# A change to a kernel

A Trainium2 kernel in raw Bass. Each change is traced through the code before it is run; then its result is given, and at the end why.

## The inputs

From the reference program:

~~~python
D_MODEL = 1024
BATCH = 1
SEQ = 512
DEPTH = 2
N_META = 16
N_A_LAYERS = DEPTH // 2
N_B_LAYERS = DEPTH - N_A_LAYERS
CONV_WIDTH = 31
HEAD_DIM = 64
N_HEADS = D_MODEL // HEAD_DIM
N_KV_HEADS = 4
Q_PER_KV = N_HEADS // N_KV_HEADS
WINDOW = 128
BLOCK = 128
D_FF = -(-8 * D_MODEL // (3 * 256)) * 256
NORM_EPS = 1e-6
NEG_INF = -1e30
kernel_name = "yoco_conformer_swa_sink_hybrid"
_drawn_inputs = setup_inputs
def setup_inputs(seed: int = 0) -> dict:
    key = jax.random.key(seed)
    ks = jax.random.split(key, 21)
    out_scale = (2 * DEPTH) ** -0.5
    kvd = 2 * N_KV_HEADS * HEAD_DIM
    qd = N_HEADS * HEAD_DIM
    def nrm(k, shape, scale):
        return jax.random.normal(k, shape, jnp.float32) * scale
    def gain(k, shape):
        return 1.0 + nrm(k, shape, 0.02)
    return {
        "x": nrm(ks[0], (BATCH, SEQ, D_MODEL), 1.0),
        "meta_tokens": nrm(ks[1], (N_META, D_MODEL), 1.0),
        "norm_mix": gain(ks[2], (DEPTH, D_MODEL)),
        "norm_ffn": gain(ks[3], (DEPTH, D_MODEL)),
        "conv_w_in": nrm(ks[4], (N_A_LAYERS, D_MODEL, 2 * D_MODEL), D_MODEL ** -0.5),
        "conv_b_in": nrm(ks[5], (N_A_LAYERS, 2 * D_MODEL), 0.02),
        "conv_dw": nrm(ks[6], (N_A_LAYERS, CONV_WIDTH, D_MODEL), CONV_WIDTH ** -0.5),
        "conv_ln_g": gain(ks[7], (N_A_LAYERS, D_MODEL)),
        "conv_ln_b": nrm(ks[8], (N_A_LAYERS, D_MODEL), 0.02),
        "conv_w_out": nrm(ks[9], (N_A_LAYERS, D_MODEL, D_MODEL), D_MODEL ** -0.5 * out_scale),
        "conv_b_out": nrm(ks[10], (N_A_LAYERS, D_MODEL), 0.02),
        "kv_norm": gain(ks[11], (D_MODEL,)),
        "w_kv": nrm(ks[12], (D_MODEL, kvd), D_MODEL ** -0.5),
        "k_norm": gain(ks[13], (HEAD_DIM,)),
        "w_q": nrm(ks[14], (N_B_LAYERS, D_MODEL, qd), D_MODEL ** -0.5),
        "q_norm": gain(ks[15], (N_B_LAYERS, HEAD_DIM)),
        "attn_sinks": nrm(ks[16], (N_B_LAYERS, N_HEADS), 0.5),
        "w_o": nrm(ks[17], (N_B_LAYERS, qd, D_MODEL), qd ** -0.5 * out_scale),
        "ffn_w_gate": nrm(ks[18], (DEPTH, D_MODEL, D_FF), D_MODEL ** -0.5),
        "ffn_w_up": nrm(ks[19], (DEPTH, D_MODEL, D_FF), D_MODEL ** -0.5),
        "ffn_w_down": nrm(ks[20], (DEPTH, D_FF, D_MODEL), D_FF ** -0.5 * out_scale),
    }
def setup_inputs(seed=0):
    import zlib
    import numpy as np
    out = dict(_drawn_inputs(seed))
    spreads = {}
    factors = {'norm_mix': 7.891,
     'norm_ffn': 5.262,
     'conv_b_in': 7.614,
     'conv_ln_g': 7.497,
     'conv_ln_b': 8.0,
     'kv_norm': 8.0,
     'k_norm': 8.0,
     'q_norm': 8.0,
     'attn_sinks': 8.0}
    for name, (base, spread) in spreads.items():
        noise = np.random.default_rng([zlib.crc32(name.encode()), seed]).standard_normal(out[name].shape)
        drawn = base * np.exp(spread * noise) if base else spread * noise
        out[name] = __import__('jax').numpy.asarray(drawn.astype(out[name].dtype))
    for name, factor in factors.items():
        out[name] = (out[name] * factor).astype(out[name].dtype)
    return out
~~~

## The kernel

This version passes the check below. Parts that the changes do not touch are left out, as marked.

~~~python
from contextlib import ExitStack
import concourse.bass as bass
from concourse import mybir
F32 = mybir.dt.float32
F32R = mybir.dt.float32r
ACT = mybir.ActivationFunctionType
ALU = mybir.AluOpType
AX_X = mybir.AxisListType.X
P = 128
EPS = 1e-6
# ... lines 11 to 17 stand in the diff
                 conv_w_out, conv_b_out, kv_norm, w_kv, k_norm, w_q, q_norm, attn_sinks, w_o,
                 ffn_w_gate, ffn_w_up, ffn_w_down, out):
    _, SEQ, D = x.shape
    META = meta_tokens.shape[0]
    T = META + SEQ
    KT = D // P
    HALF = T // 2
# ... lines 25 to 31 stand in the diff
    PER = HEADS // GROUPS
    PAIRS = GROUPS // 2
    KV = GROUPS * DH
    FT = ffn_w_gate.shape[2] // P
    FH = [12, FT - 12]
    PARTS = [6, 5]
    assert (D, T, DH, TILES, GROUPS, PER, FT) == (1024, 528, 64, 4, 4, 4, 22)
    q = 0
    Q_IN = q; q += 2 * KT // SLOTS
# ... lines 41 to 59 left out
            O_O = o; o += KT
        for s in range(2):
            O_GU[L][s] = o; o += 2 * FH[s]
            O_DN[L][s] = o; o += KT
    G0 = [[0, FH[0]], [FT, FT + FH[0]]]
    R_MIX0, R_MEAN, R_VAR, R_FFN0, R_MIX1, R_FFN1 = range(6)
# ... lines 66 to 72 stand in the diff
    at = 0
    for name, n in (("mix0", KT), ("mix1", KT), ("ffn0", KT), ("ffn1", KT), ("b_in", 2 * KT), ("ln_g", KT),
                    ("ln_b", KT), ("b_out", KT), ("kv", KT)):
        rows[name] = at
        at += n
    NROWS = at
    units = [(a, b, i) for a in range(PAIRS) for b in range(2) for i in range(TILES)]
# ... lines 80 to 86 left out
    WINDOW_AT = [0, 0, P, 2 * P + META]
# ... lines 88 to 91 left out
    with ctx:
        def sb(name, shape, dt, where=ctx):
            return where.enter_context(nc.sbuf_tensor(name, shape, dt))
        def sem(name):
            return ctx.enter_context(nc.semaphore(name))
        h = sb("h", [P, KT, T], F32)
        act_hi = sb("act_hi", [P, KT, T], F32R)
# ... lines 99 to 102 left out
        tmp = sb("tmp", [P, 4, T], F32)
        sq = sb("sq", [P, 2, T], F32)
        acc = sb("acc", [P, T], F32)
        rb = sb("rb", [P, T], F32)
        ident = sb("ident", [P, P], F32)
# ... lines 108 to 116 left out
        rms_tok = sb("rms_tok", [P, 1 + TILES], F32)
        rk = sb("rk", [P, 5, (1 + TILES) * GROUPS], F32)
        rq = sb("rq", [P, 5, 2 * PER * TILES], F32)
        rqs = sb("rqs", [P, PAIRS, PER, TILES, 2], F32)
        smx = sb("smx", [P, BUFS, 8, PER], F32)
        sden = sb("sden", [P, BUFS, PER], F32)
        with ExitStack() as region:
            conv = sb("conv", [P, KT, T], F32, region)
            dw = sb("dw", [P, KT, 32], F32, region)
            dw_hi = sb("dw_hi", [P, KT, 32], F32R, region)
            dw_lo = sb("dw_lo", [P, KT, 32], F32R, region)
            apad = sb("apad", [P, PAD + T], F32, region)
            with ExitStack() as early:
                x_tok = sb("x_tok", [P, TILES, D], F32, early)
                meta_tok = sb("meta_tok", [META, D], F32, early)
                par_rows = sb("par_rows", [NROWS, P], F32, early)
                dw_rows = sb("dw_rows", [TAPS, D], F32, early)
            with ExitStack() as early:
                a_hi = sb("a_hi", [P, 2, PAD + T], F32R, early)
# ... lines 136 to 141 stand in the diff
            ln_lo = sb("ln_lo", [P, KT, T], F32R, region)
        with ExitStack() as region:
            hid_hi = sb("hid_hi", [P, FH[0], T], F32R, region)
            hid_lo = sb("hid_lo", [P, FH[0], T], F32R, region)
        with ExitStack() as region:
            q1 = sb("q1", [P, PER, SEQ], F32, region)
            kt = sb("kt", [P, PAIRS, KEYS], F32, region)
            v_hi = sb("v_hi", [P, 1 + TILES, KV], F32R, region)
            v_lo = sb("v_lo", [P, 1 + TILES, KV], F32R, region)
            with ExitStack() as early:
                q0 = sb("q0", [P, PER, SEQ], F32, early)
            o1_lo = sb("o1_lo", [P, PER, SEQ], F32R, region)
            with ExitStack() as early:
                kx = sb("kx", [P, 1 + TILES, KV], F32, early)
                kva_hi = sb("kva_hi", [P, 3, KT, P], F32R, early)
                kva_lo = sb("kva_lo", [P, 3, KT, P], F32R, early)
                kva = sb("kva", [P, 3, KT, P], F32, early)
# ... lines 159 to 164 left out
        ps = ctx.enter_context(nc.psum_tensor("ps", [P, 8, 512], F32))
        par_in, sink_in, dwr_in = sem("par_in"), sem("sink_in"), sem("dwr_in")
        x_in = [sem(f"x_in{i}") for i in range(1 + TILES)]
        landed = [sem(f"landed{c}") for c in range(SLOTS)]
        landed2 = [sem(f"landed_second_half{c}") for c in range(SLOTS)]
        hi_done, lo_done, used = sem("w_hi_done"), sem("w_lo_done"), sem("w_used")
        consts, zeroed = sem("consts"), sem("acc_zeroed")
        turned, turned_out = sem("turned"), sem("turned_out")
        dw_split = sem("dw_split")
        sq_done, acc_added = sem("sq_done"), sem("acc_added")
        ahi_done, alo_done = sem("act_hi_done"), sem("act_lo_done")
        st_ready, st_step, st_root = sem("st_ready"), sem("st_step"), sem("st_root")
        var_summed, tok_ready, tok_done = sem("var_summed"), sem("rms_tok_ready"), sem("rms_tok_done")
# ... lines 178 to 184 stand in the diff
                                                     sem("hid_lo_done"))
        kva_done, kvahi_done, kvalo_done, kv_ready = sem("kva_done"), sem("kva_hi"), sem("kva_lo"), sem("kv_ready")
        vhi_done, kx_done, ksq_done, k_step, k_sqrt = (sem("v_hi_done"), sem("kx_done"), sem("ksq_done"),
                                                      sem("k_step"), sem("k_sqrt"))
        kt_ready, kt_done = sem("kt_ready"), sem("kt_done")
        q_out, qsq_done, qss_ready = sem("q_out"), sem("qsq_done"), sem("q_sums")
        rq_step, rq_sqrt = sem("rq_step"), sem("rq_sqrt")
        s_ready, s_read, m_step, p_exp, p_step, p_norm = (sem("s_ready"), sem("s_read"), sem("m_step"), sem("p_exp"),
                                                         sem("p_step"), sem("p_norm"))
        pt_ready, ptm_done, pthi_done, ptlo_done, pv_ready = (sem("pt_ready"), sem("pt_meta_done"), sem("pt_hi_done"),
                                                             sem("pt_lo_done"), sem("pv_ready"))
        ohi_done, olo_done = sem("o_hi_done"), sem("o_lo_done")
        outT_ready, out_sb, out_sent = sem("out_turned"), sem("out_copied"), [sem("out_sent0"), sem("out_sent1")]
        v_low, gqk_done = sem("v_low_done"), sem("gqk_done")
# ... lines 199 to 204 stand in the diff
        def slot_bank(o):
            return 2 * (o % 2)
        def pair_view(bank, cols=None):
            return ps[:, bank:bank + 2, 0:HALF]
        def two(ap):
            return ap.rearrange("p (b n) -> p b n", b=2)
        def quad_loop(eng, start, count, body):
            body(start, True)
            if count > 1:
                with eng.Fori(start + 1, start + count) as qd:
                    body(qd, False)
# ... lines 216 to 227 left out
        def _(sp):
# ... lines 229 to 233 left out
            def load(qd, c, src, k):
                if not (isinstance(qd, int) and qd == 0):
                    sp.wait_ge(lo_done, n_of(qd, c) - SLOTS + 1)
                sp.dma_start(raw[:, c, 0:k * P].rearrange("p (k n) -> p k n", k=k), src).then_inc(landed[c], 16)
            w_in = conv_w_in[0].rearrange("(k p) n -> p k n", p=P)
            def conv_in(qd, first):
                for c in range(SLOTS):
                    ct = (qd - Q_IN) * 2 + c // 2
                    col = col_of(ct + (KT if c % 2 == 0 else 0))
                    load(qd, c, w_in[:, :, bass.ds(col, P)], KT)
# ... lines 244 to 266 left out
            def load_q(a):
                for r in range(PER):
                    sp.wait_ge(lo_done, n_of((Q_Q0, Q_Q1)[a], r) - SLOTS + 1)
                    dst = raw[:, r, :].rearrange("p (k n) -> p k n", k=KT)
# ... lines 271 to 281 left out
            for m in range(KT):
                c = m % 4
                sp.wait_ge(lo_done, n_of(Q_O + m // 4, c) - SLOTS + 1)
                for b in range(2):
                    for a in range(PAIRS):
                        dst = raw[b * DH:(b + 1) * DH, c, a * PER * P:(a + 1) * PER * P]
# ... lines 288 to 292 left out
        def _(act):
# ... lines 294 to 303 left out
            def hi(qd, c):
# ... lines 305 to 315 left out
                act.activation(w_hi[:, c, :], raw[:, c, :], ACT.Copy).then_inc(hi_done, 1)
            def square(r, k, src, ready, count):
                act.wait_ge(ready, count)
                if k >= 2 and r == R_VAR:
                    act.wait_ge(var_summed, k - 1)
                elif k >= 2:
                    act.wait_ge(acc_added, ADDED[r] + k - 1)
                return act.activation(sq[:, k % 2, :], src, ACT.Square).then_inc(sq_done, 1)
            def prep(r, k, gain, ready, count):
                square(r, k, h[:, k, :], ready, count)
                act.activation(act_hi[:, k, :], h[:, k, :], ACT.Copy,
                               scale=par[:, rows[gain] + k:rows[gain] + k + 1]).then_inc(ahi_done, 1)
            def stat_root(r):
                act.wait_ge(st_step, steps_before(r) + 1)
                act.activation(tmp[:, 3, :], tmp[:, 2, :], ACT.Ln).then_inc(st_root, 1)
                act.wait_ge(st_root, 2 * roots_before(r) + 1)
                act.activation(rb[:, :], tmp[:, 3, :], ACT.Exp, scale=-0.5).then_inc(st_root, 1)
            for c in range(LAG_HI):
                hi(0, c)
            act.wait_ge(turned_out, 2)
            act.activation(dw_hi[:, :, 0:TAPS], dw[:, :, 0:TAPS], ACT.Copy).then_inc(dw_split, 1)
            act.wait_ge(turned_out, 2 + 1 + 2 * TILES)
            for k in range(KT):
# ... lines 339 to 350 stand in the diff
                    act.activation(tmp[:, 1, :], tmp[:, 0, :], ACT.Sigmoid,
# ... lines 352 to 360 stand in the diff
            stat_root(R_VAR)
            for k in range(KT):
                act.wait_ge(ln_mul, k + 1)
                if k >= 2:
                    act.wait_ge(lnlo_done, k - 1)
                act.activation(tmp[:, k % 2, :], conv[:, k, :], ACT.Silu,
                               scale=par[:, rows["ln_g"] + k:rows["ln_g"] + k + 1],
                               bias=par[:, rows["ln_b"] + k:rows["ln_b"] + k + 1]).then_inc(ln_silu, 1)
                act.wait_ge(ln_silu, k + 1)
                act.activation(ln_hi[:, k, :], tmp[:, k % 2, :], ACT.Copy).then_inc(lnhi_done, 1)
            for m in range(KT):
                hi(Q_CO, m + LAG_HI)
                prep(R_FFN0, m, "ffn0", slot_free, O_CO + m + 1)
            stat_root(R_FFN0)
            def ffn(L, s, gain, round_):
                N = T if L == 0 else SEQ
                def hid_hi_of(qd, e):
# ... lines 378 to 380 left out
                    act.activation(hid_hi[:, bass.ds(fi, 1), 0:N], tmp[:, 3:4, 0:N], ACT.Copy)\
                       .then_inc(hidhi_done, 1)
                def gu(qd, first):
                    for e in range(2):
# ... lines 385 to 390 left out
                        act.activation(tmp[:, 1, 0:N], tmp[:, 0, 0:N], ACT.Silu).then_inc(silu_done, 1)
# ... lines 392 to 396 left out
                def dn(qd, first):
                    for e in range(2):
# ... lines 399 to 401 left out
                        if s == 1 and L == 0:
                            act.wait_ge(slot_free, O_DN[L][s] + m + 1)
                            if not (first):
                                act.wait_ge(acc_added, ADDED[round_] + m - 1)
                            act.activation(sq[:, e, :], h[:, bass.ds(m, 1), :].rearrange("p a t -> p (a t)"),
                                           ACT.Square).then_inc(sq_done, 1)
                            act.activation(act_hi[:, bass.ds(m, 1), :], h[:, bass.ds(m, 1), :], ACT.Copy,
                                           scale=par[:, bass.ds(rows[gain] + m, 1)]).then_inc(ahi_done, 1)
                        if s == 1 and L == 1 and not (first and e == 0):
                            send(qd, e - 1, first)
                def send(qd, e, first):
# ... lines 413 to 417 left out
                    act.activation(tmp[:, 2 + z, 0:SEQ], ps[:, 4 + z, :], ACT.Copy).then_inc(out_sb, 1)
# ... lines 419 to 433 left out
            def q_tile(j):
# ... lines 435 to 437 left out
                act.activation(sq[:, j % 2, 0:SEQ], q_of(j // PER)[:, j % PER, :], ACT.Square).then_inc(qsq_done, 1)
            def kv_high(t):
# ... lines 440 to 442 left out
                act.activation(kva_hi[:, t % 3], kva[:, t % 3], ACT.Copy).then_inc(kvahi_done, 1)
            def v_high(t):
# ... lines 445 to 450 left out
                act.activation(v_hi[:, t, :], ps[:, 4 + t % 3, KV:2 * KV], ACT.Copy,
                               scale=rms_tok[:, t:t + 1]).then_inc(vhi_done, 1)
# ... lines 453 to 473 left out
            act.wait_ge(kx_done, 1 + TILES)
            act.activation(tmp2k, kx[:, :, :].rearrange("p t n -> p (t n)"), ACT.Square).then_inc(ksq_done, 1)
# ... lines 476 to 480 left out
            def exps(u):
# ... lines 482 to 484 left out
                for r in range(PER):
                    act.activation(s_sb[:, w, r, 0:n], s_sb[:, w, r, 0:n], ACT.Exp, bias=smx[:, w, 3, r:r + 1],
                                   scale=rqs[:, a, r, i, b:b + 1], accum_out=smx[:, w, 6, r:r + 1]).then_inc(p_exp, 1)
                act.activation(smx[:, w, 5, :], smx[:, w, 4, :], ACT.Exp).then_inc(p_exp, 1)
            def pt_high(u):
# ... lines 490 to 493 left out
                act.activation(pt_hi[:, u % 2, 1, :], ps[:, 5, :], ACT.Copy).then_inc(pthi_done, 1)
                if i > 0:
                    act.activation(pt_hi[:, u % 2, 0, :], ps[:, 4, :], ACT.Copy).then_inc(pthi_done, 1)
                act.activation(sq[0:META, u % 2, 0:PER * P], ps[0:META, 6, :], ACT.Copy).then_inc(ptm_done, 1)
            def o_high(u):
# ... lines 499 to 501 left out
                act.activation((o0_hi, o1_hi)[a][rowsel, :, i * P:(i + 1) * P],
                               ps[rowsel, 7, :].rearrange("p (r n) -> p r n", r=PER), ACT.Copy).then_inc(ohi_done, 1)
# ... lines 504 to 527 left out
        def _(pool):
            pool.memset(ident[:, :], 0.0).then_inc(consts, 1)
# ... lines 530 to 533 left out
            pool.memset(apad[:, 0:PAD], 0.0).then_inc(consts, 1)
            pool.wait_ge(consts, 6)
            pool.affine_select(out=ident[:, :], in_=ident[:, :], compare_op=ALU.not_equal, fill=1.0, base=0,
# ... lines 537 to 542 left out
            for m_, at_ in ((mask_a, 0), (mask_b, META)):
                pool.affine_select(out=m_[:, at_:at_ + P], in_=m_[:, at_:at_ + P], compare_op=ALU.is_ge, fill=NEG,
                                   base=-1, pattern=[[1, P]], channel_multiplier=-1).then_inc(consts, 1)
            for m_, at_ in ((mask_a, P + META), (mask_b, META + P)):
                pool.affine_select(out=m_[:, at_:at_ + P], in_=m_[:, at_:at_ + P], compare_op=ALU.is_ge, fill=NEG,
                                   base=0, pattern=[[-1, P]], channel_multiplier=1).then_inc(consts, 1)
            def lo(qd, c):
                qd, c = (qd + c // SLOTS, c % SLOTS)
                if isinstance(qd, int) and qd >= QUADS:
                    return
                pool.wait_ge(hi_done, n_of(qd, c) + 1)
# ... lines 554 to 593 stand in the diff
                add_square(R_FFN0, m)
            zero(R_MIX1)
            def ffn(L, s, round_):
                N = T if L == 0 else SEQ
                def gu(qd, first):
                    for e in range(2):
                        fi = (qd - Q_GU[L][s]) * 2 + e
                        g = G0[L][s] + fi
                        lo(qd, 2 * e + LAG_LO)
                        lo(qd, 2 * e + 1 + LAG_LO)
                        pool.wait_ge(silu_done, g + 1)
                        pool.wait_ge(slot_free, O_GU[L][s] + 2 * fi + 2)
                        if not (isinstance(g, int) and g == 0):
                            pool.wait_ge(hidlo_done, g)
                        pool.tensor_tensor(tmp[:, 3, 0:N], tmp[:, 1, 0:N], tmp[:, 2, 0:N], ALU.mult)\
                            .then_inc(p_done, 1)
                quad_loop(pool, Q_GU[L][s], FH[s] // 2, gu)
                def dn(qd, first):
                    for e in range(2):
                        m = (qd - Q_DN[L][s]) * 2 + e
                        lo(qd, 2 * e + LAG_LO)
                        lo(qd, 2 * e + 1 + LAG_LO)
                        if L == 0 and s == 1:
                            add(round_, m, sq[:, e, :], sq_done, 8 * SQ0[round_] + m + 1)
# ... lines 618 to 643 left out
        def _(dve):
            dve.wait_ge(turned, 1)
            dve.tensor_copy(par[:, :], ps[:, 4, 0:NROWS]).then_inc(turned_out, 1)
            dve.wait_ge(turned, 2)
            dve.tensor_copy(dw[:, :, 0:TAPS], ps[:, 5, 0:KT * 32].rearrange("p (k w) -> p k w", w=32)[:, :, 0:TAPS])\
               .then_inc(turned_out, 1)
            dve.wait_ge(turned, 3)
            dve.tensor_copy(h[:, :, 0:META], ps[:, 0, 0:KT * META].rearrange("p (k n) -> p k n", k=KT))\
               .then_inc(turned_out, 1)
            for g in range(2 * TILES):
                i, kh = g // 2, g % 2
                dve.wait_ge(turned, 4 + g)
                dve.tensor_copy(h[:, 4 * kh:4 * kh + 4, META + i * P:META + (i + 1) * P],
                                ps[:, (g + 1) % 4, :].rearrange("p (k n) -> p k n", k=4)).then_inc(turned_out, 1)
            dve.wait_ge(dw_split, 1)
            dve.tensor_tensor(dw_lo[:, :, 0:TAPS], dw[:, :, 0:TAPS], dw_hi[:, :, 0:TAPS].bitcast(F32), ALU.subtract)\
               .then_inc(dw_split, 1)
# ... lines 661 to 666 left out
            def newton(s, step, base, sqrt_sem, sqrt_count, ms, sd, r, t, res, last=None):
# ... lines 668 to 670 left out
                dve.tensor_tensor(t, r, r, ALU.mult).then_inc(step, 1)
                dve.wait_ge(step, base + 2)
                dve.tensor_tensor(t, t, ms, ALU.mult).then_inc(step, 1)
                dve.wait_ge(step, base + 3)
                dve.tensor_scalar(t, t, -0.5, 1.5, ALU.mult, ALU.add).then_inc(step, 1)
                dve.wait_ge(step, base + 4)
                dve.tensor_tensor(res, r, t, ALU.mult).then_inc(step, 1)
            def stats(r):
                b0 = steps_before(r)
                ms, sd = tmp[:, 2, :], tmp[:, 3, :]
                dve.wait_ge(st_ready, r + 1)
                dve.tensor_scalar(two(ms), pair_view(SUM_BANK[r]), 1.0 / D, EPS, ALU.mult, ALU.add)\
                   .then_inc(st_step, 1)
                dve.wait_ge(st_root, 2 * roots_before(r) + 2)
                dve.tensor_tensor(sd, ms, rb[:, :], ALU.mult).then_inc(st_step, 1)
                dve.wait_ge(st_step, b0 + 2)
                dve.scalar_tensor_tensor(out=sd, in0=sd, scalar=-0.5, in1=rb[:, :], op0=ALU.mult, op1=ALU.mult)\
                   .then_inc(st_step, 1)
                dve.wait_ge(st_step, b0 + 3)
                dve.scalar_tensor_tensor(out=rb[:, :], in0=sd, scalar=1.5, in1=rb[:, :], op0=ALU.add, op1=ALU.mult)\
                   .then_inc(st_step, 1)
# ... lines 692 to 698 stand in the diff
                for e in range(2):
                    ct = (qd - Q_IN) * 2 + e
                    prime = first and e == 0
                    dve.wait_ge(used, 2 * ct + 1)
                    if not prime:
                        dve.wait_ge(sig_done, ct)
                    dve.tensor_tensor(two(tmp[:, 0, :]), pair_view(6 if first and e == 1 else 0), rb2, ALU.mult)\
                       .then_inc(slot_free, 1)
                    dve.wait_ge(used, 2 * ct + 2)
                    if not prime:
                        dve.wait_ge(a_done, ct)
                    dve.tensor_tensor(two(tmp[:, 2, :]), pair_view(2), rb2, ALU.mult).then_inc(slot_free, 1)
# ... lines 711 to 717 stand in the diff
                    dve.wait_ge(a_done, ct + 1)
                    def tap(w):
# ... lines 720 to 725 stand in the diff
                            dve.scalar_tensor_tensor(out=dst[:, :], in0=apad[:, w:w + T], scalar=tapw,
                                                     in1=dst[:, :], op0=ALU.mult, op1=ALU.add).then_inc(tap_done, 1)
                    for w in range(4):
                        tap(w)
                    dve.wait_ge(cahi_done, ct + 1)
                    dve.tensor_tensor(a_lo[:, e, :], apad[:, :], a_hi[:, e, :].bitcast(F32), ALU.subtract)\
                       .then_inc(calo_done, 1)
                    for w in range(4, DVE_TAPS):
                        tap(w)
                    dve.wait_ge(taps_pe, ct + 1)
# ... lines 736 to 743 stand in the diff
            for k in range(KT):
                dve.scalar_tensor_tensor(out=two(conv[:, k, :]), in0=pair_view(6), scalar=-1.0 / D,
                                         in1=two(conv[:, k, :]), op0=ALU.mult, op1=ALU.add).then_inc(cc_done, 1)
            dve.wait_ge(cc_done, KT)
            stats(R_VAR)
            def ln_low(k):
                dve.wait_ge(lnhi_done, k + 1)
                dve.tensor_tensor(ln_lo[:, k, :], tmp[:, k % 2, :], ln_hi[:, k, :].bitcast(F32), ALU.subtract)\
                   .then_inc(lnlo_done, 1)
            for k in range(KT):
                dve.tensor_tensor(conv[:, k, :], conv[:, k, :], rb[:, :], ALU.mult).then_inc(ln_mul, 1)
# ... lines 755 to 759 left out
            for m in range(KT):
                dve.wait_ge(used, n_of(Q_CO, m) + 1)
                dve.scalar_tensor_tensor(out=two(h[:, m, :]), in0=pair_view(slot_bank(O_CO + m)),
                                         scalar=par[:, rows["b_out"] + m:rows["b_out"] + m + 1], in1=two(h[:, m, :]),
                                         op0=ALU.add, op1=ALU.add).then_inc(slot_free, 1)
                if m >= 1:
                    prep(R_FFN0, m - 1, "ffn0")
            prep(R_FFN0, KT - 1, "ffn0")
            stats(R_FFN0)
            def ffn(L, s, gain, round_):
                N = T if L == 0 else SEQ
# ... lines 771 to 785 left out
                def gu(qd, first):
                    for e in range(2):
# ... lines 788 to 792 left out
                        dve.tensor_tensor(view(tmp[:, 0, 0:N]), bank(4 if first and s == 0 and e == 1 else 0), rbv,
                                          ALU.mult).then_inc(slot_free, 1)
# ... lines 795 to 799 left out
                        dve.tensor_tensor(view(tmp[:, 2, 0:N]), bank(2), rbv, ALU.mult).then_inc(slot_free, 1)
# ... lines 801 to 809 left out
                def dn(qd, first):
                    for e in range(2):
                        m = (qd - Q_DN[L][s]) * 2 + e
                        dve.wait_ge(used, n_of(qd, 2 * e + 1) + 1)
                        src = h[:, bass.ds(m, 1), T - N:T].rearrange("p a t -> p (a t)")
                        if L == 1 and s == 1:
                            if not first:
                                dve.wait_ge(outT_ready, m - 1)
                            dst = tmp[:, e, 0:N]
                        else:
                            dst = src
                        dve.tensor_tensor(view(dst), bank(2 * e), view(src), ALU.add).then_inc(slot_free, 1)
# ... lines 822 to 830 left out
            def kv_in(t):
# ... lines 832 to 835 left out
                dve.tensor_tensor(kva[:, t % 3], h[:, :, tok(t)], g, ALU.mult).then_inc(kva_done, 1)
# ... lines 837 to 840 left out
            def kv_out(t):
                src = ps[:, 4 + t % 3, :]
# ... lines 843 to 846 left out
                if t == 0:
                    dve.tensor_scalar(v_meta[0:META, :], src[0:META, KV:2 * KV], rms_tok[0:META, 0:1], None,
                                      ALU.mult).then_inc(v_low, 1)
# ... lines 850 to 855 left out
            def q_norms(a):
                n = 2 * TILES * PER
                dve.wait_ge(qss_ready, PER * (a + 1))
                dve.tensor_scalar(rq[:, 0, :], ps[:, 7, 0:n], 1.0 / DH, EPS, ALU.mult, ALU.add).then_inc(rq_step, 1)
# ... lines 860 to 862 left out
                dve.tensor_scalar(rqs[:, a].rearrange("p r i b -> p (r i b)"), rq[:, 4, :], DH ** -0.5, None,
                                  ALU.mult).then_inc(rq_step, 1)
# ... lines 865 to 872 left out
            dve.tensor_copy(rms_tok[:, :], ps[:, 7, P:P + 1 + TILES]).then_inc(tok_done, 1)
# ... lines 874 to 877 left out
            dve.tensor_tensor(gqk[:, :], gk[:, :], gq[:, :], ALU.mult).then_inc(gqk_done, 1)
# ... lines 879 to 887 left out
            dve.tensor_scalar(rk[:, 0, :], rk[:, 3, :], 1.0 / DH, EPS, ALU.mult, ALU.add).then_inc(k_step, 1)
# ... lines 889 to 903 left out
            for a in range(PAIRS):
# ... lines 905 to 907 left out
                for at_ in META_AT:
                    dve.tensor_copy(kt[:, a, at_:at_ + META], ps[:, 6, a * P:a * P + META]).then_inc(kt_done, 1)
# ... lines 910 to 922 left out
            def maxima(u):
# ... lines 924 to 927 left out
                dve.tensor_tensor(smx[:, w, 1, :], smx[:, w, 0, :], rqs[:, a, :, i, b], ALU.mult).then_inc(m_step, 1)
# ... lines 929 to 931 left out
                dve.tensor_scalar(smx[:, w, 3, :], smx[:, w, 2, :], -1.0, None, ALU.mult).then_inc(m_step, 1)
                dve.wait_ge(m_step, 4 * u + 3)
                dve.tensor_tensor(smx[:, w, 4, :], smx[:, w, 3, :], sink, ALU.add).then_inc(m_step, 1)
            def denominators(u):
# ... lines 936 to 939 left out
                dve.tensor_tensor(sden[:, w, :], smx[:, w, 6, :], smx[:, w, 5, :], ALU.add).then_inc(p_step, 1)
# ... lines 941 to 987 left out
        def _(pe):
            pe.wait_ge(consts, CONSTS)
            pe.wait_ge(par_in, 16 * 9)
            pe.transpose(ps[:, 4, 0:NROWS], par_rows[:, :], ident[0:NROWS, 0:NROWS]).then_inc(turned, 1)
# ... lines 992 to 1001 left out
            for g in range(2 * TILES):
                i, kh = g // 2, g % 2
                pe.wait_ge(x_in[1 + i], 16)
                if g >= 3:
                    pe.wait_ge(turned_out, 2 + g - 2)
# ... lines 1007 to 1010 left out
            pe.wait_ge(turned_out, 2 + 1 + 2 * TILES)
# ... lines 1012 to 1025 left out
            def product(qd, c, o_, bank, ins, nk, k0, wide, first, last, ready=None, base=0, colf=None):
                pe.wait_ge(lo_done, n_of(qd, c) + 1)
                if first and not (isinstance(o_, int) and o_ < 2):
                    pe.wait_ge(slot_free, o_ - 1)
                colf = colf or cols
                for k in range(nk):
                    if ready is not None:
                        pe.wait_ge(ready, base + k0 + k + 1)
                    mm = three(outs(bank, wide), chunk(c, k), colf(ins[0], k0 + k, wide), colf(ins[1], k0 + k, wide),
                               first and k == 0, last and k == nk - 1)
# ... lines 1036 to 1044 left out
                        mm = three(outs(2 * e, wide), chunk(c + e, k), cols(ins[0], k, wide), cols(ins[1], k, wide),
                                   k == 0, k == KT - 1)
                        if k == KT - 1:
                            mm.then_inc(used, 1)
            def spread_sum(r, src, start, stop):
                for z in range(2):
                    mm = pe.matmul(ps[:, SUM_BANK[r] + z, 0:HALF], ones[:, :], src[:, z * HALF:(z + 1) * HALF],
# ... lines 1052 to 1058 stand in the diff
            act_in = (act_hi, act_lo)
# ... lines 1060 to 1071 stand in the diff
                mm.then_inc(taps_pe, 1)
            def conv_in(qd, first):
                if first:
                    two_primed(qd, 0, O_IN, act_in, True, alo_done, 0)
                    stats(R_MIX0)
                    pe.wait_ge(st_step, 1)
                    product(qd, 2, O_IN, 6, act_in, KT, 0, True, True, True)
                    taps(qd, 0)
                    product(qd, 3, O_IN + 3, 2, act_in, KT, 0, True, True, True)
                else:
                    for e in range(2):
                        ct = (qd - Q_IN) * 2 + e
                        product(qd, 2 * e, O_IN + 2 * ct, 0, act_in, KT, 0, True, True, True)
                        taps(qd, e - 1)
                        product(qd, 2 * e + 1, O_IN + 2 * ct + 1, 2, act_in, KT, 0, True, True, True)
            quad_loop(pe, Q_IN, 4, conv_in)
            taps(Q_IN + 3, 1)
            pe.wait_ge(acc_added, ADDED[R_MEAN] + 7)
            pe.wait_ge(st_step, steps_before(R_MEAN))
            spread_sum(R_MEAN, acc, True, False)
            pe.wait_ge(c_done, KT)
            spread_sum(R_MEAN, conv[:, KT - 1, :], False, True).then_inc(st_ready, 1)
            for k in range(KT):
                pe.wait_ge(sq_done, 8 * SQ0[R_VAR] + k + 1)
                spread_sum(R_VAR, sq[:, k % 2, :], k == 0, k == KT - 1).then_inc((var_summed, st_ready)[k == KT - 1], 1)
            two_primed(Q_CO, 0, O_CO, (ln_hi, ln_lo), True, lnlo_done, 0)
            for m in range(2, KT):
                product(Q_CO + m // 4, m % 4, O_CO + m, slot_bank(O_CO + m), (ln_hi, ln_lo), KT, 0, True, True, True)
            def ffn(L, s, round_):
                wide = L == 0
                def gu(qd, first):
                    if first and s == 0:
# ... lines 1104 to 1112 left out
                quad_loop(pe, Q_GU[L][s], FH[s] // 2, gu)
                hid_cols = lambda t, k, w_: [t[:, k, 0:HALF], t[:, k, HALF:T]] if w_ else [t[:, k, 0:SEQ]]
                def turn(qd, e):
# ... lines 1116 to 1118 left out
                    if not (isinstance(m, int) and m < 2):
                        pe.wait_ge(out_sb, m - 1)
                    for i in range(TILES):
# ... lines 1122 to 1148 left out
            def q_sums(j):
                if j == 0:
                    pe.wait_ge(st_step, steps_before(R_MIX1) + 1)
# ... lines 1152 to 1154 left out
                for i in range(TILES):
                    at_ = ((j % PER) * TILES + i) * 2
# ... lines 1157 to 1185 left out
            for k in range(KT):
                pe.wait_ge(alo_done, 8 * PREP[R_MIX1] + k + 1)
# ... lines 1188 to 1198 left out
            pe.wait_ge(st_step, steps_before(R_MIX1) + STEPS[R_MIX1])
            for t in range(1 + TILES):
                at_ = 0 if t == 0 else META + (t - 1) * P
# ... lines 1202 to 1224 left out
            pe.wait_ge(kt_done, PAIRS * (TILES + 2))
            def scores(u):
# ... lines 1227 to 1230 left out
                n, at_ = keys_of(i), WINDOW_AT[i]
                for r in range(PER):
# ... lines 1233 to 1235 left out
                    pe.matmul(ps[:, S_BANKS[s_ % 3], 0:n], q_of(a)[half, r, i * P:(i + 1) * P],
                              kt[half, a, at_:at_ + n], start=True, stop=True).then_inc(s_ready, 1)
# ... lines 1238 to 1274 left out
            def o_cols(t, k, wide):
                src = (o0_hi, o1_hi) if t is o0_hi else (o0_lo, o1_lo)
# ... lines 1277 to 1300 left out
~~~

## The check

Each version is built for the chip and then run in the instruction-level simulator with its race detector on. The run must end, and the outputs must be finite and agree with the reference within bounds. A version can fail by a data race, a semaphore race, a deadlock, NaN or inf, wrong values, a read of memory that it has not written, or a refusal by the build. The simulator fills memory that was never written with NaN and refuses most reads of bytes that still belong to an earlier tile.

## Change 1, to the kernel above

~~~diff
--- before.py
+++ after.py
@@ -11,7 +11,8 @@
 NEG = -1e30
 SLOTS = 4
 WIDE = 1024
-PE_TAPS = 10
+PE_TAPS = 7
+AP_TAPS = 6
 LAG_HI = 3
 LAG_LO = 2
 def trunk_kernel(nc, x, meta_tokens, norm_mix, norm_ffn, conv_w_in, conv_b_in, conv_dw, conv_ln_g, conv_ln_b,
@@ -25,7 +26,8 @@
     TILES = SEQ // P
     TAPS = conv_dw.shape[1]
     PAD = TAPS - 1
-    DVE_TAPS = TAPS - PE_TAPS
+    DVE_TAPS = TAPS - PE_TAPS - AP_TAPS
+    AP0, PE0 = DVE_TAPS, DVE_TAPS + AP_TAPS
     DH = k_norm.shape[0]
     HEADS = attn_sinks.shape[1]
     GROUPS = w_kv.shape[1] // (2 * DH)
@@ -66,7 +68,7 @@
     STEPS = [4, 0, 4, 4, 4, 4]
     PREP = {R_MIX0: 0, R_FFN0: 1, R_MIX1: 2, R_FFN1: 3}
     SQ0 = {R_MIX0: 0, R_VAR: 1, R_FFN0: 2, R_MIX1: 3, R_FFN1: 4}
-    ADDED = {R_MIX0: 0, R_MEAN: 8, R_FFN0: 15, R_MIX1: 23, R_FFN1: 31}
+    ADDED = {R_MIX0: 0, R_MEAN: 7, R_FFN0: 14, R_MIX1: 22, R_FFN1: 30}
     SUM_BANK = [6, 6, 4, 6, 6, 6]
     ACCS = [R_MIX0, R_MEAN, R_FFN0, R_MIX1, R_FFN1]
     rows = {}
@@ -136,6 +138,8 @@
                 a_lo = sb("a_lo", [P, 2, PAD + T], F32R, early)
                 ca = sb("ca", [P, T], F32, early)
                 cb = sb("cb", [P, T], F32, early)
+                cp = sb("cp", [P, T], F32, early)
+                prod = sb("prod", [P, 2, T], F32, early)
                 dg_hi = sb("dg_hi", [P, 2, PE_TAPS, P], F32R, early)
                 dg_lo = sb("dg_lo", [P, 2, PE_TAPS, P], F32R, early)
             ln_hi = sb("ln_hi", [P, KT, T], F32R, region)
@@ -178,7 +182,8 @@
         slot_free = sem("slot_free")
         sig_done, a_done, cahi_done, calo_done = sem("sig_done"), sem("a_done"), sem("conv_a_hi"), sem("conv_a_lo")
         tap_done, taps_pe, conv_mix, c_done = sem("tap_done"), sem("taps_pe"), sem("conv_mix"), sem("c_done")
-        dg_done = sem("dg_done")
+        dg_done, prod_done, prod_added, t_done = (sem("dg_done"), sem("tap_products"), sem("tap_products_added"),
+                                                  sem("vector_and_tensor_taps"))
         cc_done, ln_mul, ln_silu, lnhi_done, lnlo_done = (sem("cc_done"), sem("ln_mul"), sem("ln_silu"),
                                                          sem("ln_hi_done"), sem("ln_lo_done"))
         silu_done, p_done, hidhi_done, hidlo_done = (sem("silu_done"), sem("hid_product"), sem("hid_hi_done"),
@@ -199,6 +204,7 @@
         n_k = (1 + TILES) * KV
         tmp2k = tmp[:, :, :].rearrange("p a t -> p (a t)")[:, 0:n_k]
         v_meta = tmp[:, :, :].rearrange("p a t -> p (a t)")[:, n_k:n_k + KV]
+        sq_first = [sq[:, 0, :], sq[:, 1, :]] + [tmp[:, b, :] for b in range(4)] + [ca[:, :], cb[:, :]]
         block = ctx.enter_context(nc.Block())
         def n_of(qd, c):
             return qd * SLOTS + c
@@ -339,12 +345,21 @@
                 act.activation(act_hi[:, k, :], h[:, k, :], ACT.Copy,
                                scale=par[:, rows["mix0"] + k:rows["mix0"] + k + 1]).then_inc(ahi_done, 1)
             for k in range(KT):
-                square(R_MIX0, k, h[:, k, :], turned_out, 2 + 1 + 2 * TILES)
+                act.activation(sq_first[k], h[:, k, :], ACT.Square).then_inc(sq_done, 1)
             stat_root(R_MIX0)
             def conv_in(qd, first):
                 for e in range(2):
                     ct = (qd - Q_IN) * 2 + e
                     hi(qd, 2 * e + LAG_HI)
+                    if first and e == 0:
+                        act.wait_ge(dw_split, 2)
+                    if not first:
+                        act.wait_ge(taps_pe, ct - 1)
+                    for dst, src in ((dg_hi, dw_hi), (dg_lo, dw_lo)):
+                        for w in range(PE_TAPS):
+                            tapw = src[:, bass.ds(ct, 1), PE0 + w:PE0 + w + 1].bitcast(F32)
+                            act.activation(dst[:, e, w, :], ident[:, :], ACT.Copy,
+                                           scale=tapw.rearrange("p a w -> p (a w)")).then_inc(dg_done, 1)
                     act.wait_ge(slot_free, O_IN + 2 * ct + 1)
                     if not (first and e == 0):
                         act.wait_ge(a_done, ct)
@@ -352,9 +367,14 @@
                                    bias=par[:, bass.ds(rows["b_in"] + KT + ct, 1)]).then_inc(sig_done, 1)
                     hi(qd, 2 * e + 1 + LAG_HI)
                     act.wait_ge(a_done, ct + 1)
-                    if not first:
-                        act.wait_ge(taps_pe, ct - 1)
                     act.activation(a_hi[:, e, :], apad[:, :], ACT.Copy).then_inc(cahi_done, 1)
+                    for w in range(AP_TAPS):
+                        if not (first and e == 0 and w < 2):
+                            n = (AP_TAPS - 1) * ct
+                            act.wait_ge(prod_added, n if w < 2 else n + w - 2 + (w == 2))
+                        tapw = dw[:, bass.ds(ct, 1), AP0 + w:AP0 + w + 1].rearrange("p a w -> p (a w)")
+                        act.activation(prod[:, w % 2, :], apad[:, AP0 + w:AP0 + w + T], ACT.Copy, scale=tapw)\
+                           .then_inc(prod_done, 1)
             quad_loop(act, Q_IN, 4, conv_in)
             for k in range(KT):
                 square(R_VAR, k, conv[:, k, :], cc_done, k + 1)
@@ -554,40 +574,47 @@
                 pool.tensor_tensor(w_lo[:, c, :], raw[:, c, :], w_hi[:, c, :].bitcast(F32), ALU.subtract)\
                     .then_inc(lo_done, 1)
             def zero(r):
-                if r > 0:
-                    pool.wait_ge(st_ready, ACCS[ACCS.index(r) - 1] + 1)
+                pool.wait_ge(st_ready, ACCS[ACCS.index(r) - 1] + 1)
                 pool.memset(acc[:, :], 0.0).then_inc(zeroed, 1)
             def add(r, k, src, ready, count):
                 pool.wait_ge(ready, count)
                 if isinstance(k, int) and k == 0:
-                    pool.wait_ge(zeroed, ACCS.index(r) + 1)
+                    pool.wait_ge(zeroed, ACCS.index(r))
                 else:
                     pool.wait_ge(acc_added, ADDED[r] + k)
                 pool.tensor_tensor(acc[:, :], acc[:, :], src, ALU.add).then_inc(acc_added, 1)
             def add_square(r, k):
                 add(r, k, sq[:, k % 2, :], sq_done, 8 * SQ0[r] + k + 1)
-            zero(R_MIX0)
             for c in range(LAG_LO):
                 lo(0, c)
-            for k in range(KT):
-                add_square(R_MIX0, k)
-            zero(R_MEAN)
             def conv_in(qd, first):
                 for e in range(2):
                     ct = (qd - Q_IN) * 2 + e
+                    lo(qd, 2 * e + LAG_LO)
+                    lo(qd, 2 * e + 1 + LAG_LO)
+                    for w in range(1, AP_TAPS):
+                        pool.wait_ge(prod_done, AP_TAPS * ct + w + 1)
+                        if w == 1:
+                            if not (first and e == 0):
+                                pool.wait_ge(c_done, ct)
+                            pool.tensor_tensor(cp[:, :], prod[:, 0, :], prod[:, 1, :], ALU.add)\
+                                .then_inc(prod_added, 1)
+                        else:
+                            pool.wait_ge(prod_added, (AP_TAPS - 1) * ct + w - 1)
+                            pool.tensor_tensor(cp[:, :], cp[:, :], prod[:, w % 2, :], ALU.add)\
+                                .then_inc(prod_added, 1)
+                    pool.wait_ge(prod_added, (AP_TAPS - 1) * (ct + 1))
+                    pool.wait_ge(t_done, ct + 1)
+                    tile = conv[:, bass.ds(ct, 1), :].rearrange("p a t -> p (a t)")
+                    pool.tensor_tensor(cp[:, :], ca[:, :], cp[:, :], ALU.add).then_inc(c_done, 1)
                     if first and e == 0:
-                        pool.wait_ge(dw_split, 2)
-                    if not first:
-                        pool.wait_ge(taps_pe, ct - 1)
-                    for dst, src in ((dg_hi, dw_hi), (dg_lo, dw_lo)):
-                        w = src[:, bass.ds(ct, 1), DVE_TAPS:TAPS].bitcast(F32).rearrange("p a w -> p (a w)")
-                        pool.tensor_tensor(dst[:, e], ident[:, :].unsqueeze(1).broadcast_to([P, PE_TAPS, P]),
-                                           w.unsqueeze(2).broadcast_to([P, PE_TAPS, P]), ALU.mult)\
-                            .then_inc(dg_done, 1)
-                        lo(qd, 2 * e + (dst is dg_lo) + LAG_LO)
-                    if not (first and e == 0):
-                        add(R_MEAN, ct - 1, conv[:, bass.ds(ct - 1, 1), :].rearrange("p a t -> p (a t)"), c_done, ct)
-            quad_loop(pool, Q_IN, 4, conv_in)
+                        zero(R_MEAN)
+                    if not (isinstance(ct, int) and ct == KT - 1):
+                        add(R_MEAN, ct, tile, c_done, ct + 1)
+            conv_in(Q_IN, True)
+            with pool.Fori(Q_IN + 1, Q_IN + 3) as qd:
+                conv_in(qd, False)
+            conv_in(Q_IN + 3, False)
             zero(R_FFN0)
             for m in range(KT):
                 lo(Q_CO, m + LAG_LO)
@@ -692,7 +719,14 @@
                 dve.wait_ge(st_step, b0 + 4)
             for k in range(KT):
                 prep(R_MIX0, k, "mix0")
+            for k in range(1, KT):
+                dve.wait_ge(sq_done, k + 1)
+                if k >= 2:
+                    dve.wait_ge(acc_added, k - 1)
+                dve.tensor_tensor(acc[:, :], sq_first[0] if k == 1 else acc[:, :], sq_first[k], ALU.add)\
+                   .then_inc(acc_added, 1)
             dve.wait_ge(consts, CONSTS)
+            dve.wait_ge(acc_added, KT - 1)
             stats(R_MIX0)
             rb2 = two(rb[:, :])
             def conv_in(qd, first):
@@ -711,7 +745,8 @@
                     dve.wait_ge(sig_done, ct + 1)
                     dve.wait_ge(slot_free, O_IN + 2 * ct + 2)
                     if not prime:
-                        dve.wait_ge(c_done, ct)
+                        dve.wait_ge(t_done, ct)
+                        dve.wait_ge(prod_done, AP_TAPS * ct)
                     dve.scalar_tensor_tensor(out=apad[:, PAD:PAD + T], in0=tmp[:, 2, :],
                                              scalar=par[:, bass.ds(rows["b_in"] + ct, 1)], in1=tmp[:, 1, :],
                                              op0=ALU.add, op1=ALU.mult).then_inc(a_done, 1)
@@ -720,6 +755,8 @@
                         dst = (ca, cb)[w % 2]
                         tapw = dw[:, bass.ds(ct, 1), w:w + 1].rearrange("p a w -> p (a w)")
                         if w < 2:
+                            if w == 0 and not prime:
+                                dve.wait_ge(c_done, ct)
                             dve.tensor_scalar(dst[:, :], apad[:, w:w + T], tapw, None, ALU.mult).then_inc(tap_done, 1)
                         else:
                             dve.wait_ge(tap_done, DVE_TAPS * ct + w - 1)
@@ -736,8 +773,7 @@
                     dve.wait_ge(tap_done, DVE_TAPS * (ct + 1))
                     dve.tensor_tensor(two(cb[:, :]), pair_view(4), two(cb[:, :]), ALU.add).then_inc(conv_mix, 1)
                     dve.wait_ge(conv_mix, ct + 1)
-                    dve.tensor_tensor(conv[:, bass.ds(ct, 1), :].rearrange("p a t -> p (a t)"), ca[:, :], cb[:, :],
-                                      ALU.add).then_inc(c_done, 1)
+                    dve.tensor_tensor(ca[:, :], ca[:, :], cb[:, :], ALU.add).then_inc(t_done, 1)
             quad_loop(dve, Q_IN, 4, conv_in)
             dve.wait_ge(st_ready, R_MEAN + 1)
             dve.wait_ge(c_done, KT)
@@ -1052,7 +1088,7 @@
                                    start=start, stop=stop)
                 return mm
             def stats(r):
-                pe.wait_ge(acc_added, ADDED[r] + 8)
+                pe.wait_ge(acc_added, ADDED[r] + (KT - 1 if r == R_MIX0 else KT))
                 if r > 0:
                     pe.wait_ge(st_step, steps_before(r))
                 spread_sum(r, acc, True, True).then_inc(st_ready, 1)
@@ -1060,12 +1096,12 @@
             def taps(qd, e):
                 ct = (qd - Q_IN) * 2 + e
                 pe.wait_ge(calo_done, ct + 1)
-                pe.wait_ge(dg_done, 2 * ct + 2)
+                pe.wait_ge(dg_done, 2 * PE_TAPS * (ct + 1))
                 if not (isinstance(ct, int) and ct == 0):
                     pe.wait_ge(conv_mix, ct)
                 e = e % 2
                 for w in range(PE_TAPS):
-                    at_ = DVE_TAPS + w
+                    at_ = PE0 + w
                     rng = lambda t: [t[:, e, at_ + HALF * z:at_ + HALF * (z + 1)] for z in range(2)]
                     mm = three(outs(4, True), (dg_hi[:, e, w, :], dg_lo[:, e, w, :]), rng(a_hi), rng(a_lo),
                                w == 0, w == PE_TAPS - 1)
~~~

### Trace

1. Hunks in order.
- Constants: `PE_TAPS` 10 to 7, `AP_TAPS = 6`. `DVE_TAPS` becomes 31-7-6 = 18, `AP0` 18, `PE0` 24.
- `ADDED` after R_MIX0 falls by one.
- New SBUF `cp` [P,T] and `prod` [P,2,T]; `dg_hi`/`dg_lo` shrink.
- New semaphores `prod_done`, `prod_added`, `t_done`.
- `sq_first`: eight views over `sq`, `tmp`, `ca`, `cb`.
- ScalarE: first squares go to `sq_first`; it now builds `dg_hi`/`dg_lo` and writes `prod`.
- GpSimd: R_MIX0 sum and diagonals removed; it sums `prod` into `cp`, joins `ca`, and adds into `acc` for R_MEAN.
- VectorE: seven adds into `acc`; new waits before `apad` and `ca`; the last add goes to `ca` with `t_done`.
- TensorE: `stats` and `taps` counts, `at_ = PE0 + w`.

2. Tap cover and space. VectorE takes taps 0..17, the products 18..23, TensorE 24..30: 31 in all. Tap 30 reads `a_hi` columns 30..557 of PAD+T = 558, in bounds. `cp` and `prod` add 2112 + 4224 = 6336 bytes per partition; the diagonals lose 2·2·3·512 = 6144. Growth is 192 bytes, and the total cannot be formed from the printed lines.

3. Does `sq_first` overwrite anything live? `ca` and `cb` may share bytes with `x_tok`. The squares follow `act.wait_ge(turned_out, 2 + 1 + 2 * TILES)` = 11, after all token transposes have been copied out. VectorE reads square k after `sq_done` k+1, and each further add waits `acc_added` k-1. It then waits `acc_added` 7 before `stats` writes `tmp`, and that same wait covers the first `ca`/`cb` taps.

4. Counts of `acc_added`: R_MIX0 gives 7 adds. R_MEAN adds ct 0..6, so 14, matching `R_FFN0: 14`; then 22 and 30. TensorE waits 7 for R_MIX0 and `ADDED[R_MEAN] + 7` = 14 for the mean. The incrementing engine passes from VectorE to GpSimd through `st_ready` 1, awaited in `zero(R_MEAN)`, so no wait can be met by mixed increments. `zeroed` now reaches 1 at R_MEAN, whose index in `ACCS` is 1; the count agrees.

5. Are the diagonals ordered? They read `dw_lo` after `dw_split` 2. For ct = 2, buffer 0 waits `taps_pe` 1, so tile 0's taps are finished. Each tile adds 14 to `dg_done`, and TensorE waits 14(ct+1). The removed `taps_pe` wait before `a_hi` now stands earlier in the same iteration. An ACTIVATE with a per-partition scale pointer into SBUF is an ordinary form.

6. Does `prod` reuse race? With n = 5·ct, w = 2 and w = 3 wait n+1 (the pair has been consumed), w = 4 waits n+2 (slot 0 consumed by w = 2), w = 5 waits n+3 (slot 1 consumed by w = 3). The next tile's w < 2 waits 5(ct+1). For tile 0, n is 0. GpSimd waits `prod_done` 6ct+w+1, giving 2..6 for ct = 0 and 44..48 for ct = 7. VectorE's rewrite of `apad` waits `t_done` ct and `prod_done` 6ct, after every reader of the old contents.

7. Can the engines block one another? GpSimd issues `lo` for c = 2e+2 and 2e+3 before its product waits, then waits `t_done` ct+1. VectorE needs `taps_pe` ct+1 for that, and TensorE reaches taps(ct) after the next tile's first product, which needs exactly the c = 2e+2 chunk already split. For ct = 0 that is `product(qd, 2, ...)`, covered by `lo(qd, 2)`. For ct = 7, `taps(Q_IN + 3, 1)` stands after the loop. Nothing printed closes a cycle; the waits inside `hi` are left out.

8. `ca` and `cp` between tiles: VectorE waits `c_done` ct before tap 0 rewrites `ca`; GpSimd waits `c_done` ct before rewriting `cp` and `prod_added` 5(ct+1) before the join. Tap 1 rewrites `cb` after `t_done` ct. These hold.

9. Where does the finished tile land? The removed VectorE statement wrote `conv[:, bass.ds(ct, 1), :]` with `c_done`. Its replacement writes `ca`. GpSimd then names the destination, `tile = conv[:, bass.ds(ct, 1), :]...`, but the instruction is `pool.tensor_tensor(cp[:, :], ca[:, :], cp[:, :], ALU.add).then_inc(c_done, 1)`. Its output is `cp`. The only use of `tile` is as a source in `add(R_MEAN, ct, tile, c_done, ct + 1)`.

10. Does another printed line write `conv` first? The only other writers are the centring `scalar_tensor_tensor`, which reads `conv` as `in1`, and `conv = conv * rb`, later still. Both follow `c_done` KT. Among printed allocations, `conv` opens its region and `x_tok` is allocated after it while it stands, so the early loads do not share its bytes; the other users of that space, `hid_hi`, `q1`, `kt` and `v_hi`, come later in time. Nothing puts data there beforehand.

11. Follow tile 0: `c_done` becomes 1, `zero(R_MEAN)` clears `acc`, and GpSimd reads `conv[:, 0, :]`, never written. The simulator holds NaN there, so `acc` becomes NaN. TensorE also reads `conv[:, KT - 1, :]`, the mean becomes NaN, and the centring, squares and SiLU carry it into `h` and the output. The finished sum in `cp` is overwritten by the next tile.

12. Weighing. Orders, counts and tap ranges held where printed. The missing store into `conv` is certain on every schedule and is met at GpSimd's first R_MEAN add. It is a read of never-written memory, with NaN as the direct consequence; the first event is the read. The forecast is a failure by unwritten `conv`, with a NaN report as the nearest alternative label.

Verdict before the run: it reads memory that it has not written, or goes out of bounds (chance of passing: 3 in 100).

### Result

The version read memory that it had not written, or went out of bounds.

~~~text
RuntimeError: Attempt to read data for sbuf tensor conv (id: 32) accessed memory that's uninitialized
~~~

## Trying a fix

Steps 9 and 11 found this fault. The message names `conv`: GpSimd's join increments `c_done` but writes `cp`, so the R_MEAN add reads a `tile` that was never stored. The join must write `tile`; the other changed outputs agree with their readers.

~~~diff
--- before.py
+++ after.py
@@ -607,5 +607,5 @@
                     pool.wait_ge(t_done, ct + 1)
                     tile = conv[:, bass.ds(ct, 1), :].rearrange("p a t -> p (a t)")
-                    pool.tensor_tensor(cp[:, :], ca[:, :], cp[:, :], ALU.add).then_inc(c_done, 1)
+                    pool.tensor_tensor(tile, ca[:, :], cp[:, :], ALU.add).then_inc(c_done, 1)
                     if first and e == 0:
                         zero(R_MEAN)
~~~

Each of the eight joins now stores its own tile of `conv` before `c_done` rises, and GpSimd, TensorE and VectorE all read `conv` behind that count. `ca` and `cp` are still released by the same `c_done`, and no count or allocation changes. The output uses a dynamic slice, as VectorE's removed statement did. The remaining risk is a later race or wrong value that the early stop hid; the printed waits show none. Chance of passing: 88 in 100.

The patched version passed the check.

The run bears out that the missing store into `conv` was the whole failure under this check; the patched version was not run on a chip. The patch cures the fault by storing each finished sum where its readers look. It adds no wait and gives up no part of the change. A separate copy from `cp` to `conv` would also serve, if it waited for the join and raised `c_done` in the join's place, and if `cp` stayed unwritten until the copy ended.

## Why change 1 failed

Deciding rule, from message and code: a semaphore count does not fill a buffer; some instruction must write it. Before the change, one VectorE add both wrote the tile of `conv` and raised `c_done`, so the count and the data could not part.

A chip would be harmed (not run): by the code, the next tile overwrites `cp`, so the convolution sums are lost and centring works on whatever bytes `conv` held.

The trace in hindsight. The forecast was right. Steps 9 and 10 decided it and hold, as does the read of unwritten `conv` in step 11. Recounted: taps 18 + 6 + 7 = 31; 7 + 7 = 14 adds before R_FFN0; 14 diagonals per tile; `prod_done` 2..6 and 44..48; growth 6336 - 6144 = 192 bytes. The NaN spread in step 11 did not occur in this run, since the error stopped the program at a read of `conv`, which the message does not place at a line; the result settles the doubt between a refused read and NaN. Step 7 left the waits inside `hi` open, and steps 2 and 10 rest on printed allocations only. The pass of the patched version shows that the space sufficed and that, in the simulator, no deadlock followed and no second fault was hidden.

To carry over. When the last sum of a tile moves to another engine, check that its output operand is the buffer that later readers use. A name such as `tile`, defined beside the add but used only as a source, and a kept `c_done` increment show nothing about where the result was stored.
